# A change to a kernel

A Trainium2 kernel in raw Bass. Each change is traced through the code before it is run; then its result is given, and at the end why.

## The inputs

From the reference program:

~~~python
D_MODEL = 2048
BATCH = 1
SEQ = 512
DEPTH = 2
CHUNK = 64
HEAD_DIM = 64
D_MIX = D_MODEL
A_HEADS = (D_MIX // 2) // HEAD_DIM
A_WIDTH = A_HEADS * HEAD_DIM
A_LEFT_CHUNKS = 8
A_BAND = (A_LEFT_CHUNKS + 1) * CHUNK
MAX_REL_DIST = 128
B_HEADS = (D_MIX - A_WIDTH) // HEAD_DIM
B_WIDTH = B_HEADS * HEAD_DIM
B_KV_HEADS = max(1, B_HEADS // 8)
B_KV_WIDTH = B_KV_HEADS * HEAD_DIM
B_WINDOW = 128
B_BAND_CHUNKS = max(1, B_WINDOW // CHUNK)
B_BAND = B_BAND_CHUNKS * CHUNK
ROPE_THETA = 10000.0
EPS = 1e-6
NEG = -1e30
COL_SIZES = [A_WIDTH, A_WIDTH, A_WIDTH, A_WIDTH, B_WIDTH, B_KV_WIDTH, B_KV_WIDTH, B_WIDTH]
D_IN = sum(COL_SIZES)
SPLITS = [int(v) for v in np.cumsum(COL_SIZES)[:-1]]
kernel_name = "hybrid_chunked_relbias_swa_sink_gated"
_drawn_inputs = setup_inputs
def setup_inputs(seed: int = 0) -> dict:
    key = jax.random.key(seed)
    ks = jax.random.split(key, 8)
    x = jax.random.normal(ks[0], (BATCH, SEQ, D_MODEL), jnp.float32)
    norm_g = 1.0 + 0.02 * jax.random.normal(ks[1], (DEPTH, D_MODEL), jnp.float32)
    w_in = jax.random.normal(ks[2], (DEPTH, D_MODEL, D_IN), jnp.float32) * (D_MODEL ** -0.5)
    a_rel_bias = 0.1 * jax.random.normal(ks[3], (DEPTH, A_HEADS, 2 * MAX_REL_DIST + 1), jnp.float32)
    b_sinks = 0.5 * jax.random.normal(ks[4], (DEPTH, B_HEADS), jnp.float32)
    w_out = jax.random.normal(ks[5], (DEPTH, D_MIX, D_MODEL), jnp.float32) * (D_MIX ** -0.5)
    final_norm_g = 1.0 + 0.02 * jax.random.normal(ks[6], (D_MODEL,), jnp.float32)
    return {"x": x, "norm_g": norm_g, "w_in": w_in, "a_rel_bias": a_rel_bias,
            "b_sinks": b_sinks, "w_out": w_out, "final_norm_g": final_norm_g}
def setup_inputs(seed=0):
    import zlib
    import numpy as np
    out = dict(_drawn_inputs(seed))
    spreads = {}
    factors = {'norm_g': 8.0, 'a_rel_bias': 8.0, 'b_sinks': 8.0, 'final_norm_g': 2.79}
    for name, (base, spread) in spreads.items():
        noise = np.random.default_rng([zlib.crc32(name.encode()), seed]).standard_normal(out[name].shape)
        drawn = base * np.exp(spread * noise) if base else spread * noise
        out[name] = __import__('jax').numpy.asarray(drawn.astype(out[name].dtype))
    for name, factor in factors.items():
        out[name] = (out[name] * factor).astype(out[name].dtype)
    return out
~~~

## The kernel

This version passes the check below. Parts that the changes do not touch are left out, as marked.

~~~python
from contextlib import ExitStack
import numpy as np
import concourse.bass as bass
from concourse import mybir
F32 = mybir.dt.float32
F32R = mybir.dt.float32r
ALU = mybir.AluOpType
ACT = mybir.ActivationFunctionType
P = 128
SEQ = 512
D_MODEL = 2048
DEPTH = 2
HEAD_DIM = 64
CHUNK = 64
# ... lines 15 to 20 left out
SCALE = HEAD_DIM ** -0.5
NEG = -1e30
LOWEST = 3.0e38
KT = D_MODEL // P
QT = SEQ // P
PAIRS = A_WIDTH // P
PTS = 4
KC = KT // PTS
A_SLOTS = 4 * PAIRS
IN_TILES = (4 * A_WIDTH + 2 * B_WIDTH + 2 * KV_WIDTH) // P
OUT_TILES = D_MODEL // P
TILES = IN_TILES + OUT_TILES
W_PAD = 2
E_A = 8
E_B = 4
E_LAYER = PAIRS * (E_A + E_B)
V_LAYER = PAIRS + 1
ROPES = PAIRS + 1
# ... lines 39 to 44 stand in the diff
VECTOR_OUT = [k for k in range(KT) if k not in POOL_OUT]
EXT = 640
PT_STEP = 384
PT_B = 896
PT_COLS = 2 * PT_B
N_CONST = 5
def trunk(nc, xT, w, rb, sinks, gains, cos, sin, eye, flip, ext, xs, out):
    with ExitStack() as ctx:
        def sb(name, shape, dt=F32):
            return ctx.enter_context(nc.sbuf_tensor(name, shape, dt))
        def bank(name):
            return ctx.enter_context(nc.psum_tensor(name, [P, SEQ], F32))
        def sem(name):
            return ctx.enter_context(nc.semaphore(name))
        act_hi = sb("act_hi", [P, KT, SEQ], F32R)
        act_lo = sb("act_lo", [P, KT, SEQ], F32R)
        xy = sb("xy", [P, KT, SEQ])
        w_raw = sb("w_raw", [P, 2, KT * P])
        w_hi = sb("w_hi", [P, 2, KT * P], F32R)
        w_lo = sb("w_lo", [P, 2, KT * P], F32R)
        strips = sb("strips", [P, 2, SEQ])
        q_st = sb("q_st", [P, 2, SEQ], F32R)
        k_hi2 = sb("k_hi2", [P, 2, SEQ], F32R)
        k_lo2 = sb("k_lo2", [P, 2, SEQ], F32R)
        v_st = sb("v_st", [P, 1536], F32R)
        pt_hi = sb("pt_hi", [P, PT_COLS], F32R)
        pt_lo = sb("pt_lo", [P, PT_COLS], F32R)
# ... lines 72 to 77 stand in the diff
        flip_sb = sb("flip_sb", [P, P])
        ones_sb = sb("ones_sb", [P, P])
        mask_b = sb("mask_b", [P, 192])
        gain_sb = sb("gain_sb", [P, (DEPTH + 1) * KT])
        nsink = sb("nsink", [P, DEPTH * 2 * PAIRS])
        psink = sb("psink", [P, DEPTH * 2 * PAIRS])
        psink_now = sb("psink_now", [P, 2])
        nsink_now = sb("nsink_now", [P, 2])
        eps_sb = sb("eps_sb", [P, 1])
        nmax = sb("nmax", [P, 2, 2])
        psum_e = sb("psum_e", [P, 2, 2])
        sink_e = sb("sink_e", [P, 2, 2])
        denom = sb("denom", [P, 2, 2])
        rden = sb("rden", [P, 2, 2])
        t_q, t_k, t_sw, t_ot, t_gate, t_graw, t_cos = (temp[:, i, :] for i in range(7))
        t_v = t_q
        res = [t_q, t_k]
        sq = [t_sw, t_ot]
        acc = [t_graw, t_gate]
# ... lines 97 to 100 left out
        ps_s = [bank("ps_s0"), bank("ps_s1")]
        ps_t = [bank("ps_t0"), bank("ps_t1")]
        ps_o = [bank("ps_o0"), bank("ps_o1")]
        const_in = sem("const_in")
# ... lines 105 to 111 left out
        x_ready = sem("x_ready")
# ... lines 113 to 121 left out
        sq_done = sem("sq_done")
        sq_even_done = sem("sq_even_done")
        nsink_set = sem("nsink_set")
# ... lines 125 to 131 stand in the diff
        q_done = sem("q_done")
        k_hi_done = sem("k_hi_done")
        k_done = sem("k_done")
# ... lines 135 to 159 left out
        out_made = [sem("out_made0"), sem("out_made1")]
# ... lines 161 to 169 left out
        def pair_a(L, a):
            return L * (2 * PAIRS) + a
# ... lines 172 to 187 left out
        def turned_views(kind, pt, ps, e):
            if kind == "a":
                i = e % QT
                first = pt[:, i * P:(i + 1) * P]
# ... lines 192 to 194 left out
            first = e // 2 * PT_B
# ... lines 196 to 201 left out
        def _(sp):
# ... lines 203 to 211 left out
            def load_residual(L, j, par):
                sp.dma_start(res[par], xs[bass.ds(L * (KT * P) + j * P, P), :]).then_inc(res_in[par], 16)
            def store_x(L, j):
                with sp.If(L < DEPTH - 1):
                    sp.wait_ge(x_ready, L * KT + (j + (KT + 1)))
                    sp.dma_start(xs[bass.ds(L * (KT * P) + (j + KT) * P, P), :], xy_tile(j)).then_inc(x_stored, 16)
            sp.dma_start(w_raw[:, 0, :], w[0]).then_inc(w_in[0], 16)
            sp.dma_start(gain_sb[:, :], gains).then_inc(gains_in, 16)
# ... lines 220 to 225 left out
            sp.dma_start(psink[:, :], sink_rows).then_inc(const_in, 16)
            for dst, src in ((cos_sb, cos), (sin_sb, sin), (eye_sb, eye), (flip_sb, flip)):
                sp.dma_start(dst[:, :], src).then_inc(const_in, 16)
            for c in range(X_DMAS):
                sp.wait_ge(x_in[c], 16)
                sp.sem_inc(x_ready, n)
            with sp.Fori(0, DEPTH) as L:
# ... lines 233 to 235 left out
                with sp.If(L < 1):
                    sp.dma_start(xs[0:D_MODEL, :], xT).then_inc(x_stored, 16)
# ... lines 238 to 251 left out
                sp.wait_ge(x_stored, L * (16 * OUT_TILES) + 16)
# ... lines 253 to 256 left out
                with sp.Fori(1, OUT_TILES // 2) as o:
                    for s in range(2):
                        sp.wait_ge(x_ready, L * KT + (o * 2 + (s + KT - 1)))
# ... lines 260 to 264 left out
            for k in range(KT):
                if k in POOL_OUT:
                    sp.wait_ge(out_made[1], POOL_OUT.index(k) + 1)
                else:
                    sp.wait_ge(out_made[0], VECTOR_OUT.index(k) + 1)
                sp.dma_start(out[k * P:(k + 1) * P, :], xy[:, k, :]).then_inc(out_stored, 16)
            sp.wait_ge(out_stored, 16 * KT)
            sp.wait_ge(x_stored, 16 + (DEPTH - 1) * 16 * OUT_TILES)
        @block.tensor
        def _(pe):
# ... lines 275 to 280 left out
            def project(T, s, pt, ks=None, ready=None, ps=None, count=False):
                ps = ps_proj[s % 2] if ps is None else ps
                pe.wait_ge(w_lo_done, T * PTS + (s * PTS + pt + 1))
                for k in (range(pt * KC, (pt + 1) * KC) if ks is None else ks):
# ... lines 285 to 287 left out
                    mm = product(ps[:, :], s, k, k == 0, last)
                    if last:
                        mm.then_inc(proj_done, 1)
                if count:
                    mm.then_inc(rows_done, 1)
            def wait_bank(T, s):
                pe.wait_ge(proj_free, T + (s - 1))
            def turn_v(v):
                pe.wait_ge(proj_free, v)
                for t in range(QT):
                    mm = pe.transpose(ps_o[0][:, t * P:(t + 1) * P], t_v[:, t * P:(t + 1) * P], eye_sb[:, :])
                mm.then_inc(v_turned, 1)
# ... lines 300 to 311 left out
            def turn_a(e0, e):
                i = e % QT
                pe.wait_ge(normed, e0 + (e + 1))
                if e >= 2:
                    pe.wait_ge(pt_done, e0 + (e - 1))
                for kt in range(i + 1):
                    mm = pe.transpose(ps_t[e % 2][:, kt * P:(kt + 1) * P], probs[:, e % 2, kt * P:(kt + 1) * P],
                                      flip_sb[:, :])
                mm.then_inc(turned, 1)
            def values_a(v, e0, h):
                if h == 0:
                    pe.wait_ge(v_done, v + 1)
                pe.wait_ge(pt_done, e0 + (h + 1) * QT)
                for kt in range(QT):
                    for part in (pt_hi, pt_lo):
                        mm = pe.matmul(ps_o[h][:, kt * P:SEQ], a_v[:, kt, h * P:(h + 1) * P],
                                       part[:, kt * (PT_STEP + P):kt * PT_STEP + SEQ],
                                       start=(kt == 0 and part is pt_hi), stop=(kt == QT - 1 and part is pt_lo))
                mm.then_inc(o_done, 1)
            def scores_b(g, v, e0, e, kv):
# ... lines 332 to 337 left out
                for i in (2 * j, 2 * j + 1):
# ... lines 339 to 343 left out
                    mm = pe.matmul(dst, qs, k_lo2[:, kv, keys], start=False, stop=True)
                mm.then_inc(s_done, 1)
            def turn_b(e0, e):
                j = e % 2
                pe.wait_ge(normed, e0 + (e + 1))
                if e >= 2:
                    pe.wait_ge(pt_done, e0 + (e - 1))
                c = 0
                for i in (2 * j, 2 * j + 1):
                    for half in range(2):
                        if i == 0 and half == 0:
                            continue
                        src = (i % 2) * 256 + half * P
                        mm = pe.transpose(ps_t[e % 2][:, c:c + P], probs[:, e % 2, src:src + P], eye_sb[:, :])
                        c += P
                mm.then_inc(turned, 1)
            def values_b(v, e0, h, kv):
# ... lines 361 to 363 left out
                for kt in range(QT):
                    n = min(256, SEQ - kt * P)
                    for part in (pt_hi, pt_lo):
                        mm = pe.matmul(ps_o[h][:, kt * P:kt * P + n], b_v[:, kv, kt, h * 64:h * 64 + P],
                                       part[:, h * PT_B + kt * 256:h * PT_B + kt * 256 + n], start=(kt == 0 and part is pt_hi),
                                       stop=(kt == QT - 1 and part is pt_lo), skip_group_check=True)
                mm.then_inc(o_done, 1)
            def attend(att, p):
                if att is None:
                    return
                kind, g, v, e0, kv = att
# ... lines 375 to 387 stand in the diff
                        scores_b(g, v, e0, p, kv)
            def unit(T, slots, att, last_is_v):
                for s in range(slots):
                    wait_bank(T, s)
                    for pt in range(PTS):
                        p = s * PTS + pt
                        attend(att, p)
                        if last_is_v and p == 1:
# ... lines 396 to 405 stand in the diff
            with pe.Fori(0, DEPTH) as L:
                T = tile0(L)
                for s in range(4):
# ... lines 409 to 419 stand in the diff
                unit(T + (A_SLOTS + 4), 2, att_b(L, 0, 0), True)
                with pe.Fori(2, PAIRS // 2 + 1) as u:
                    unit(T + (u * 2 + (A_SLOTS + 2)), 2, att_b(L, u - 1, 0), False)
                with pe.Fori(PAIRS // 2 + 1, PAIRS) as u:
                    unit(T + (u * 2 + (A_SLOTS + 2)), 2, att_b(L, u - 1, 1), False)
                O = T + IN_TILES
# ... lines 426 to 428 left out
                wait_bank(O, 0)
                for pt in range(PTS):
                    attend(last_att, pt)
                    for k in range(pt % 2 * 8, min(pt % 2 * 8 + 8, KT - 1)):
                        dst, wh, wl = ps_proj[0][:, :], w_hi[:, 0, k * P:(k + 1) * P], w_lo[:, 0, k * P:(k + 1) * P]
                        if pt < 2:
                            if k % KC == 0:
                                pe.wait_ge(w_lo_done, O * PTS + (k // KC + 1))
# ... lines 437 to 439 left out
                        else:
                            y_ready(k)
                            mm = pe.matmul(dst, wh, act_lo[:, k, :], start=False, stop=False)
                mm.then_inc(part_done, 1)
                wait_bank(O, 1)
                for pt in range(PTS):
                    attend(last_att, PTS + pt)
                    project(O, 1, pt, ks=[k for k in range(pt * KC, (pt + 1) * KC) if k < KT - 1])
                for s in range(2):
                    project(O, s, PTS - 1, ks=[KT - 1], ready=y_ready if s == 0 else None)
                with pe.Fori(1, OUT_TILES // 2) as o:
                    for s in range(2):
                        wait_bank(O + o * 2, s)
# ... lines 453 to 458 stand in the diff
                return nc.scalar.activation(dst, src, ACT.Copy, scale=scale)
            def split_w(T, s, c, part=None):
                if c == 0:
                    act.wait_ge(w_in[s % 2], T * 8 + ((s - s % 2) * 8 + 16))
                if part is not None and c == 0:
                    act.wait_ge(part_done, part + 1)
                if c == (0 if part is None else PTS - 1):
                    act.wait_ge(proj_done, T + s)
                copy(w_hi[:, s % 2, chunk(c)], w_raw[:, s % 2, chunk(c)]).then_inc(w_hi_done, 1)
            def hi_v_a(v):
                act.wait_ge(v_turned, v + 1)
                copy(v_st[:, 0:1024].rearrange("p (t r c) -> p t r c", t=QT, c=64)[:, :, 0::3, :],
                     ps_o[0][:, :].rearrange("p (t r c) -> p t r c", t=QT, c=64)).then_inc(v_hi_done, 1)
            def hi_v_b(v):
                act.wait_ge(v_turned, v + 1)
                for kv in range(2):
                    src = ps_o[0][:, :].rearrange("p (t r c) -> p t r c", t=QT, c=64)[:, :, kv, :]
                    copy(b_v[:, kv, :, 0:64], src)
                    last = copy(b_v[:, kv, :, 128:192], src)
                last.then_inc(v_hi_done, 1)
            def hi_q(src_ready, g, reverse):
                src_ready()
                for h in range(2):
                    rows = slice(64 * h, 64 * h + 64)
                    dst = q_st[rows, h, :].rearrange("p (t c) -> p t c", t=QT)
                    src = t_q[rows, :].rearrange("p (t c) -> p t c", t=QT)
                    last = copy(dst, src[:, :, ::-1] if reverse else src, scale=SCALE)
                last.then_inc(q_hi_done, 1)
            def hi_k(src_ready):
                src_ready()
                for h in range(2):
                    for half in range(2):
                        last = copy(k_hi2[64 * half:64 * half + 64, h, :], t_k[64 * h:64 * h + 64, :])
                last.then_inc(k_hi_done, 1)
            def swap(T, s, src):
                act.wait_ge(proj_free, T + (s + 1))
                for r in range(4):
                    last = copy(t_sw[32 * r:32 * r + 32, :], src[32 * (r ^ 1):32 * (r ^ 1) + 32, :])
                last.then_inc(swapped, 1)
            def hi_p(kind, g, e0, e):
                if kind == "a" and e == QT:
                    act.wait_ge(o_done, g * 2 + 1)
                act.wait_ge(turned, e0 + (e + 1))
                dst, src = turned_views(kind, pt_hi[:, :], ps_t[e % 2], e)
                copy(dst, src).then_inc(pt_hi_done, 1)
            def softmax_a(e0, e, other):
# ... lines 505 to 511 left out
                copy(row, row, scale=rden[:, e % 2, 0:1]).then_inc(normed, 1)
            def softmax_b(e0, e, other):
# ... lines 514 to 521 left out
                other()
                act.wait_ge(rden_done, e0 + (e + 1))
                for t in range(2):
                    last = copy(rows[t], rows[t], scale=rden[:, e % 2, t:t + 1])
                last.then_inc(normed, 1)
            def half_out(g, h):
                act.wait_ge(o_done, g * 2 + (h + 1))
                copy(t_ot[64 * h:64 * h + 64, :], ps_o[h][64 - 64 * h:128 - 64 * h, :]).then_inc(o_half, 1)
            def gate(T, s, g):
                act.wait_ge(proj_free, T + (s + 1))
# ... lines 532 to 540 stand in the diff
                    (softmax_a if kind == "a" else softmax_b)(e0, p, other)
# ... lines 542 to 549 stand in the diff
                    for pt in range(PTS):
                        p = s * PTS + pt
                        attend(att, p, lambda: split_w(T, s + 1, pt))
                        if p == 1 and last == "va":
                            hi_v_a(att[2])
                        if p == 1 and last == "vb":
                            hi_v_b(att[2])
                        if p == 1 and att is not None:
                            gate(T, -4 if att[0] == "a" or last == "vb" else -1, att[1])
# ... lines 559 to 566 stand in the diff
                if kind == "b0":
                    if p == 8:
                        swap(T, 1, t_q)
                    if p == 10:
                        hi_q(lambda: act.wait_ge(rope_done, L * ROPES + 1), g, False)
                    if p == 12:
                        swap(T, 2, t_k)
                    if p == 14:
                        hi_k(lambda: act.wait_ge(rope_done, L * ROPES + 2))
                if kind == "b":
                    if p == 4:
                        swap(T, 0, t_q)
                    if p == 6:
# ... lines 580 to 586 stand in the diff
            act.wait_ge(w_in[0], 16)
            for c in range(PTS):
                copy(w_hi[:, 0, chunk(c)], w_raw[:, 0, chunk(c)]).then_inc(w_hi_done, 1)
            with act.Fori(0, DEPTH) as L:
                T = tile0(L)
                for k in range(KT):
# ... lines 593 to 596 left out
                    act.wait_ge(x_ready, L * KT + (k + 1))
                    nc.scalar.activation(act_hi[:, k, :], xy[:, k, :], ACT.Copy,
                                         scale=gain_sb[:, bass.ds(L * KT + k, 1)]).then_inc(h_hi_done, 1)
                for s in range(4):
                    for pt in range(PTS):
# ... lines 602 to 610 stand in the diff
                                    act.wait_ge(acc_done[1], j // 2)
                                nc.scalar.activation(sq[1], xy[:, j, :], ACT.Square).then_inc(sq_done, 2)
                with act.Fori(1, PAIRS) as u:
                    unit(T + u * 4, L, 4, att_a(L, u - 1), "va", ("a", pair_a(L, u), None))
                unit(T + A_SLOTS, L, 4, att_a(L, PAIRS - 1), "va", ("b0", pair_b(L, 0), None))
# ... lines 616 to 622 left out
                O = T + IN_TILES
                att = att_b(L, PAIRS - 1, 1)
                def hi_y(k):
                    if k % KC == 0 and k // KC < PTS - 1:
                        act.wait_ge(rows_done, L * ROWS_LAYER + (ROWS_LAYER // 2 + k // KC + 1))
                    if k == KT - KC:
                        act.wait_ge(proj_done, O + 1)
# ... lines 630 to 664 stand in the diff
                if scale is None:
                    return nc.vector.tensor_tensor(dst, src, hi, ALU.subtract)
                return nc.vector.scalar_tensor_tensor(out=dst, in0=src, scalar=scale, in1=hi, op0=ALU.mult,
                                                      op1=ALU.subtract)
            def split_w(T, s, c):
                dve.wait_ge(w_hi_done, T * PTS + (s * PTS + c + 1))
                low(w_lo[:, s % 2, chunk(c)], w_raw[:, s % 2, chunk(c)],
                    w_hi[:, s % 2, chunk(c)].bitcast(F32)).then_inc(w_lo_done, 1)
            def take(T, s, dst, scale=1.0, ps=None):
                dve.wait_ge(proj_done, T + (s + 2))
                nc.vector.scalar_tensor_tensor(out=dst, in0=(ps or ps_proj[s % 2])[:, :], scalar=scale, in1=rstd[:, :],
                                               op0=ALU.mult, op1=ALU.mult).then_inc(proj_free, 1)
            def lo_q(g, reverse):
                dve.wait_ge(q_hi_done, g + 1)
                for h in range(2):
                    own, other = slice(64 * h, 64 * h + 64), slice(64 - 64 * h, 128 - 64 * h)
                    dst = q_st[other, h, :].rearrange("p (t c) -> p t c", t=QT)
                    hi = q_st[own, h, :].bitcast(F32).rearrange("p (t c) -> p t c", t=QT)
                    src = t_q[own, :].rearrange("p (t c) -> p t c", t=QT)
                    last = low(dst, src[:, :, ::-1] if reverse else src, hi, SCALE)
                last.then_inc(q_done, 1)
            def lo_k(v):
                dve.wait_ge(k_hi_done, v + 1)
                for h in range(2):
                    own = slice(64 * h, 64 * h + 64)
                    for half in range(2):
                        last = low(k_lo2[64 * half:64 * half + 64, h, :], t_k[own, :], k_hi2[own, h, :].bitcast(F32))
                last.then_inc(k_done, 1)
# ... lines 693 to 698 left out
            def lo_v_b(v):
                dve.wait_ge(v_hi_done, v + 1)
                for kv in range(2):
                    last = low(b_v[:, kv, :, 64:128],
                               ps_o[0][:, :].rearrange("p (t r c) -> p t r c", t=QT, c=64)[:, :, kv, :],
                               v_st[:, :].bitcast(F32).rearrange("p (g t c) -> p g t c", g=2, t=QT)[:, kv, :, 0:64])
                last.then_inc(v_done, 1)
            def bias_a(v, i0, e0, e):
# ... lines 707 to 711 left out
                nc.vector.tensor_tensor_reduce(
                    out=probs[:, e % 2, 0:n], in0=ps_s[e % 2][:, 0:n], in1=strips[:, e // QT, SEQ - n:SEQ],
                    scale=-1.0, scalar=LOWEST, op0=ALU.add, op1=ALU.min,
                    accum_out=nmax[:, e % 2, 0:1]).then_inc(biased, 1)
            def bias_b(e0, e):
# ... lines 717 to 719 left out
                for t in range(2):
                    c0 = P if 2 * j + t == 0 else CHUNK
                    cols = slice(t * 256 + c0, t * 256 + 256)
                    last = nc.vector.tensor_tensor_reduce(
                        out=probs[:, e % 2, cols], in0=ps_s[e % 2][:, cols], in1=mask_b[:, c0 - CHUNK:192],
                        scale=-1.0, scalar=nsink_now[:, h:h + 1], op0=ALU.add, op1=ALU.min,
                        accum_out=nmax[:, e % 2, t:t + 1])
                last.then_inc(biased, 1)
            def invert(kind, e0, e, b_steps):
                dve.wait_ge(exp_done, e0 + (e + 1))
                if kind == "a":
                    nc.vector.reciprocal(rden[:, e % 2, 0:1], psum_e[:, e % 2, 0:1]).then_inc(rden_done, 1)
                else:
# ... lines 733 to 735 left out
                    nc.vector.reciprocal(rden[:, e % 2, :], denom[:, e % 2, :]).then_inc(rden_done, 1)
            def lo_p(kind, e0, e):
                dve.wait_ge(pt_hi_done, e0 + (e + 1))
                dst, src = turned_views(kind, pt_lo[:, :], ps_t[e % 2], e)
                hi, _ = turned_views(kind, pt_hi[:, :].bitcast(F32), ps_t[e % 2], e)
                low(dst, src, hi).then_inc(pt_done, 1)
# ... lines 742 to 758 left out
            def take_sinks(L, b):
                col = (L * PAIRS + b) * 2
                nc.vector.tensor_copy(nsink_now[:, :], nsink[:, bass.ds(col, 2)]).then_inc(sink_copied, 1)
                nc.vector.tensor_copy(psink_now[:, :], psink[:, bass.ds(col, 2)]).then_inc(sink_copied, 1)
# ... lines 763 to 776 stand in the diff
                    if h == 1:
                        gated(g, tile)
                other()
                if p < steps:
                    invert(kind, e0, p, (L * PAIRS + ab) * E_B)
            def duties(T, L, p, nxt):
                kind, g, v, b = nxt
# ... lines 784 to 795 stand in the diff
                        lo_q(g, True)
                    if p == 12:
                        take(T, 2, t_k)
# ... lines 799 to 810 stand in the diff
                if kind == "b":
                    if p == 6:
                        lo_q(g, False)
                        take_sinks(L, b)
            def unit(T, L, slots, att, ab, tile, last, nxt):
                for s in range(slots):
                    for pt in range(PTS):
                        p = s * PTS + pt
                        if p == 0 and last in ("va", "vb"):
# ... lines 820 to 825 stand in the diff
                        if p == 1:
                            if last == "va":
                                lo_v_a(att[2])
                            if last == "vb":
# ... lines 830 to 832 left out
                        duties(T, L, p, nxt)
            def residual(L, j, half, par, n):
                dve.wait_ge(proj_done, n + 2)
                dve.wait_ge(res_in[par], (L * (OUT_TILES // 2) + half) * 16 + 16)
                nc.vector.tensor_tensor(xy_tile(j), ps_proj[par][:, :], res[par], ALU.add
                                        ).then_inc(x_ready, 1)
                dve.wait_ge(x_ready, L * KT + (KT + 1 + j))
                dve.sem_inc(proj_free, 1)
            def sum_odd(L, j, half):
                dve.wait_ge(sq_done, L * KT + (j + 1))
# ... lines 843 to 853 stand in the diff
            nc.vector.memset(mask_b[0:64, 0:128], 0.0).then_inc(const_set, 1)
            nc.vector.memset(mask_b[64:P, 64:192], 0.0).then_inc(const_set, 1)
            nc.vector.memset(mask_b[0:64, 128:192], NEG).then_inc(const_set, 1)
            nc.vector.memset(mask_b[64:P, 0:64], NEG).then_inc(const_set, 1)
            nc.vector.memset(strips[64:P, :, SEQ - CHUNK:SEQ], NEG).then_inc(const_set, 1)
            for c in range(PTS):
                split_w(0, 0, c)
            with dve.Fori(0, DEPTH) as L:
                T = tile0(L)
                for k in range(KT):
                    dve.wait_ge(h_hi_done, L * KT + (k + 1))
                    low(act_lo[:, k, :], xy[:, k, :], act_hi[:, k, :].bitcast(F32),
                        gain_sb[:, bass.ds(L * KT + k, 1)]).then_inc(h_lo_done, 1)
# ... lines 867 to 874 stand in the diff
                        with dve.If(L < 1):
                            dve.wait_ge(rb_in, 16)
                            far = bass.AP(tensor=ext_sb.tensor, offset=ext_sb.offset + (EXT - REL),
                                          ap=[list(ext_sb.ap[0]), [0, EXT - REL]])
                            nc.vector.tensor_copy(ext_sb[:, 0:EXT - REL], far).then_inc(ext_made, 1)
# ... lines 880 to 886 stand in the diff
                with dve.Fori(1, PAIRS) as u:
                    unit(T + u * 4, L, 4, att_a(L, u - 1), u - 1, u - 1, "va", ("a", pair_a(L, u), L * V_LAYER + u, None))
                unit(T + A_SLOTS, L, 4, att_a(L, PAIRS - 1), PAIRS - 1, PAIRS - 1, "va",
                     ("b0", pair_b(L, 0), L * V_LAYER + PAIRS, 0))
# ... lines 891 to 899 left out
                O = T + IN_TILES
# ... lines 901 to 905 left out
                for p in range(2 * PTS):
                    if p < PTS:
                        other = (lambda: None) if p == 0 else (lambda: split_w(O, 1, p - 1))
                    else:
                        other = (lambda: None) if p == PTS else (lambda: split_w(O, 2, p - PTS - 1))
# ... lines 911 to 928 stand in the diff
                            for pt in range(PTS):
                                if pt == 0:
                                    residual(L, o * 2 + (s - 1), o + (s - 1), 1 - s, O + (o * 2 + (s - 1)))
                                split_w(O + o * 2, s + 1, pt)
                                if pt == 1 and s == 0:
                                    sum_odd(L + 1, o * 2 - 1, o - 1)
                    if first:
                        body(1)
                    else:
# ... lines 938 to 948 stand in the diff
            def sum_even(L, j, half):
                pool.wait_ge(sq_done, L * KT + (j + 1))
                if isinstance(half, int) and half == 0:
                    carry_wait(pool)
                    nc.gpsimd.tensor_copy(acc[0], sq[0]).then_inc(acc_done[0], 1)
                else:
                    pool.wait_ge(acc_done[0], L * (KT // 2) + half)
                    nc.gpsimd.tensor_tensor(acc[0], acc[0], sq[0], ALU.add).then_inc(acc_done[0], 1)
            def rope(n, src, r):
                pool.wait_ge(proj_free, n + 1)
                nc.gpsimd.tensor_tensor(t_cos, src, cos_sb[:, :], ALU.mult).then_inc(rope_cos, 1)
# ... lines 960 to 962 left out
                nc.gpsimd.tensor_tensor(src, t_cos, t_sw, ALU.add).then_inc(rope_done, 1)
            for j in range(0, KT, 2):
                pool.wait_ge(x_in[j * X_DMAS // KT], 16)
                dst = acc[0] if j == 0 else sq[0]
                if j >= 4:
                    pool.wait_ge(acc_done[0], j // 2)
                last = nc.gpsimd.tensor_tensor(dst, xy[:, j, :], xy[:, j, :], ALU.mult)
                if j == 0:
                    last.then_inc(acc_done[0], 1)
                else:
                    last.then_inc(sq_even_done, 1)
                    pool.wait_ge(sq_even_done, j // 2)
                    pool.wait_ge(acc_done[0], j // 2)
                    nc.gpsimd.tensor_tensor(acc[0], acc[0], sq[0], ALU.add).then_inc(acc_done[0], 1)
            pool.wait_ge(ext_made, 1)
            pool.dma_start(ext, ext_sb[:, :]).then_inc(ext_out, 16)
            pool.wait_ge(const_in, 16 * N_CONST)
            with pool.Fori(0, DEPTH) as L:
                B = tile0(L) + A_SLOTS
                rope(B + 1, t_q, L * ROPES)
                rope(B + 2, t_k, L * ROPES + 1)
                pool.wait_ge(turned, step_b(L, 0))
                carry_wait(pool)
                for c in (0, 256):
                    last = nc.gpsimd.memset(probs[:, :, c:c + CHUNK], 0.0)
                last.then_inc(pads_zero, 1)
                with pool.Fori(1, PAIRS) as b:
                    rope(B + (b * 2 + 2), t_q, L * ROPES + (b + 1))
                for k in range(0, KT, 2):
                    pool.wait_ge(y_hi_done, L * KT + (k + 1))
                    nc.gpsimd.tensor_tensor(act_lo[:, k, :], xy[:, k, :], act_hi[:, k, :].bitcast(F32),
                                            ALU.subtract).then_inc(y_lo_done[0], 1)
# ... lines 995 to 1001 stand in the diff
def tables():
    f32 = np.float32
    inv = f32(1.0) / (f32(ROPE_THETA) ** (np.arange(0, HEAD_DIM, 2, dtype=f32) / f32(HEAD_DIM)))
# ... lines 1005 to 1020 left out
def kernel(**inputs):
# ... lines 1022 to 1025 left out
    for layer in range(DEPTH):
        for n in range(TILES):
            src = (w_in[layer][:, tile_columns()[n]:tile_columns()[n] + P] if n < IN_TILES
# ... lines 1029 to 1052 left out
~~~

## The check

Each version is built for the chip and then run in the instruction-level simulator with its race detector on. The run must end, and the outputs must be finite and agree with the reference within bounds. A version can fail by a data race, a semaphore race, a deadlock, NaN or inf, wrong values, a read of memory that it has not written, or a refusal by the build. The simulator fills memory that was never written with NaN and refuses most reads of bytes that still belong to an earlier tile.

## Change 1, to the kernel above

~~~diff
--- before.py
+++ after.py
@@ -39,6 +39,8 @@
 ROWS_LAYER = 2 * (PAIRS - 1) * (PTS - 1)
 PV_A = (6, 11)
 PV_B = (5, 7)
+TURN_A = tuple(range(2, 2 + E_A))
+TURN_B = (2, 3, 5, 6)
 N_SET = 7
 X_DMAS = 8
 POOL_OUT = [2, 5, 8, 11, 14]
@@ -72,6 +74,7 @@
         probs = sb("probs", [P, 2, SEQ])
         temp = sb("temp", [P, 7, SEQ])
         rstd = sb("rstd", [P, SEQ])
+        r_cols = sb("r_cols", [P, QT])
         cos_sb = sb("cos_sb", [P, SEQ])
         sin_sb = sb("sin_sb", [P, SEQ])
         eye_sb = sb("eye_sb", [P, P])
@@ -125,7 +128,10 @@
         acc_done = [sem("acc_done0"), sem("acc_done1")]
         ms_done = sem("ms_done")
         sqrt_done = sem("sqrt_done")
+        root_done = sem("root_done")
+        spread_done = sem("spread_done")
         rstd_done = sem("rstd_done")
+        last_rstd_done = sem("last_rstd_done")
         tanh_done = sem("tanh_done")
         gate_done = sem("gate_done")
         q_hi_done = sem("q_hi_done")
@@ -375,13 +381,13 @@
                 if kind == "a":
                     if p in PV_A:
                         values_a(v, e0, PV_A.index(p))
-                    if 2 <= p < 2 + E_A:
-                        turn_a(e0, p - 2)
+                    if p in TURN_A:
+                        turn_a(e0, TURN_A.index(p))
                     if p < E_A:
                         scores_a(g, v, e0, p)
                 else:
-                    if 2 <= p < 2 + E_B:
-                        turn_b(e0, p - 2)
+                    if p in TURN_B:
+                        turn_b(e0, TURN_B.index(p))
                     if p in PV_B:
                         values_b(v, e0, PV_B.index(p), kv)
                     if p < E_B:
@@ -396,10 +402,21 @@
                             turn_v(T)
                         project(T, s, pt, count=slots == 2 and s == 1 and pt < PTS - 1)
             def mean_square(L):
-                for par in range(2):
-                    pe.wait_ge(acc_done[par], L * (KT // 2) + KT // 2)
-                pe.matmul(ps_s[0][:, :], ones_sb[:, :], acc[0], start=True, stop=False)
-                pe.matmul(ps_s[0][:, :], ones_sb[:, :], acc[1], start=False, stop=True).then_inc(ms_done, 1)
+                for t in range(QT):
+                    for part, (src, ready, count) in enumerate(((acc[0], acc_done[0], L * (KT // 2) + KT // 2),
+                                                                (acc[1], acc_done[1], L * (KT // 2 - 1) + (KT // 2 - 1)),
+                                                                (sq[1], sq_done, L * KT + KT))):
+                        if t == 0:
+                            pe.wait_ge(ready, count)
+                        mm = pe.matmul(ps_s[0][:, t:t + 1], src[:, t * P:(t + 1) * P], ones_sb[:, 0:1],
+                                       start=part == 0, stop=part == 2)
+                mm.then_inc(ms_done, 1)
+            def spread(L, ps):
+                pe.wait_ge(root_done, L + 1)
+                for t in range(QT):
+                    mm = pe.matmul(ps[:, t * P:(t + 1) * P], r_cols[:, t:t + 1].to_broadcast([P, P]), eye_sb[:, :],
+                                   start=True, stop=True)
+                mm.then_inc(spread_done, 1)
             pe.sem_inc(proj_done, 1)
             pe.sem_inc(rows_done, PTS - 1)
             pe.wait_ge(const_set, N_SET)
@@ -409,11 +426,13 @@
                     if s == 3:
                         wait_bank(T, s)
                     for pt in range(PTS):
+                        if s == 2 and pt == 1:
+                            spread(L, ps_s[1])
                         project(T, s, pt, ready=(lambda k: pe.wait_ge(h_lo_done, L * KT + (k + 1))) if s == 0 else None,
                                 ps=ps_o[0] if s == 2 else None)
                     if s == 1:
                         mean_square(L)
-                pe.wait_ge(const_in, 16 * N_CONST)
+                        pe.wait_ge(const_in, 16 * N_CONST)
                 with pe.Fori(1, PAIRS) as u:
                     unit(T + u * 4, 4, att_a(L, u - 1), True)
                 unit(T + A_SLOTS, 4, att_a(L, PAIRS - 1), True)
@@ -453,6 +472,8 @@
                         for pt in range(PTS):
                             project(O + o * 2, s, pt, count=s == 1 and pt < PTS - 1)
             mean_square(DEPTH)
+            spread(DEPTH, ps_s[1])
+            spread(DEPTH, ps_t[0])
         @block.scalar
         def _(act):
             def copy(dst, src, scale=1.0):
@@ -532,9 +553,9 @@
                 nc.scalar.activation(t_gate, t_graw, ACT.Tanh).then_inc(tanh_done, 1)
             def attend(att, p, other=lambda: None):
                 kind, g, v, e0, kv = att
-                steps, pv = (E_A, PV_A) if kind == "a" else (E_B, PV_B)
-                if 2 <= p < 2 + steps:
-                    hi_p(kind, g, e0, p - 2)
+                steps, turn, pv = (E_A, TURN_A, PV_A) if kind == "a" else (E_B, TURN_B, PV_B)
+                if p in turn:
+                    hi_p(kind, g, e0, turn.index(p))
                 if p in pv:
                     half_out(g, pv.index(p))
                 if p < steps:
@@ -542,8 +563,8 @@
                 else:
                     other()
             def square(L, j, half, par):
-                act.wait_ge(x_ready, (L + 1) * KT + (j + 1))
-                act.wait_ge(acc_done[par], (L + 1) * (KT // 2) + half)
+                act.wait_ge(x_ready, L * KT + (j + 1))
+                act.wait_ge(acc_done[par], L * (KT // 2 - par) + half)
                 nc.scalar.activation(sq[par], xy_tile(j), ACT.Square).then_inc(sq_done, 1)
             def unit(T, L, slots, att, last, nxt):
                 for s in range(slots):
@@ -559,8 +580,8 @@
                         duties(T, L, p, nxt)
             def duties(T, L, p, nxt):
                 kind, g, v = nxt
-                if kind == "a":
-                    if p == 8:
+                if kind in ("a", "a_first"):
+                    if p == (8 if kind == "a" else 10):
                         hi_q(lambda: act.wait_ge(proj_free, T + 2), g, True)
                     if p == 13:
                         hi_k(lambda: act.wait_ge(proj_free, T + 3))
@@ -580,7 +601,7 @@
                         hi_q(lambda: act.wait_ge(rope_done, v), g, False)
             def root(L):
                 act.wait_ge(ms_done, L + 1)
-                nc.scalar.activation(rstd[:, :], ps_s[0][:, :], ACT.Sqrt, scale=1.0 / D_MODEL,
+                nc.scalar.activation(r_cols[:, :], ps_s[0][:, 0:QT], ACT.Sqrt, scale=1.0 / D_MODEL,
                                      bias=eps_sb[:, 0:1]).then_inc(sqrt_done, 1)
             act.wait_ge(const_set, N_SET)
             act.wait_ge(gains_in, 16)
@@ -602,9 +623,11 @@
                         p = s * PTS + pt
                         if p == 2 * PTS:
                             root(L)
-                        duties(T, L, p, ("a", pair_a(L, 0), None))
+                        duties(T, L, p, ("a_first", pair_a(L, 0), None))
                         split_w(T, s + 1, pt)
                     if s == 0:
+                        with act.If(L > 0):
+                            square(L, KT - 1, KT // 2 - 1, 1)
                         with act.If(L < 1):
                             for j in range(1, KT, 2):
                                 if j >= 3:
@@ -630,35 +653,38 @@
                     if k in (0, KT - 2, KT - 1):
                         act.wait_ge(y_done, pair_b(L, PAIRS - 1) + {0: -1, KT - 2: 0, KT - 1: 1}[k])
                     copy(act_hi[:, k, :], xy[:, k, :]).then_inc(y_hi_done, 1)
-                for k in range(8):
-                    hi_y(k)
+                def hi_ys(first, last):
+                    for k in range(first, last):
+                        hi_y(k)
+                hi_ys(0, 8)
                 for p in range(2 * PTS):
                     if p < PTS:
-                        other = (lambda: None) if p == 0 else (lambda: split_w(O, 1, p - 1))
+                        other = (lambda: hi_ys(8, 10)) if p == 0 else (lambda: split_w(O, 1, p - 1))
                     else:
                         other = (lambda: None) if p == PTS else (lambda: split_w(O, 2, p - PTS - 1, L))
                     attend(att, p, other)
                     if p == 0:
-                        for k in range(8, KT - 1):
-                            hi_y(k)
+                        hi_ys(10, KT - 1)
                     if p == 1:
                         gate(O, -1, att[1])
                     if p == PTS - 1:
                         split_w(O, 1, PTS - 1)
                 hi_y(KT - 1)
                 split_w(O, 2, PTS - 1, L)
-                square(L, 0, 0, 0)
+                square(L + 1, 0, 0, 0)
                 with act.Fori(1, OUT_TILES // 2) as o:
                     for s in range(2):
                         for pt in range(PTS):
                             split_w(O + o * 2, s + 1, pt)
                             if pt == 0:
-                                square(L, o * 2 + (s - 1), o + (s - 1), 1 - s)
-                square(L, OUT_TILES - 1, OUT_TILES // 2 - 1, 1)
-            root(DEPTH)
+                                square(L + 1, o * 2 + (s - 1), o + (s - 1), 1 - s)
             for k in POOL_OUT:
                 nc.scalar.activation(xy[:, k, :], xy[:, k, :], ACT.Copy,
                                      scale=gain_sb[:, DEPTH * KT + k:DEPTH * KT + k + 1]).then_inc(gained, 1)
+            square(DEPTH, OUT_TILES - 1, OUT_TILES // 2 - 1, 1)
+            root(DEPTH)
+            act.wait_ge(spread_done, DEPTH + 2)
+            copy(rstd[:, :], ps_t[0][:, :]).then_inc(last_rstd_done, 1)
         @block.vector
         def _(dve):
             def low(dst, src, hi, scale=None):
@@ -763,14 +789,14 @@
                 dve.wait_ge(sink_copied, col + 2)
             def attend(att, p, L, ab, tile, other=lambda: None):
                 kind, g, v, e0, kv = att
-                steps, pv = (E_A, PV_A) if kind == "a" else (E_B, PV_B)
+                steps, turn, pv = (E_A, TURN_A, PV_A) if kind == "a" else (E_B, TURN_B, PV_B)
                 if p < steps:
                     if kind == "a":
                         bias_a(v, L * PAIRS + ab, e0, p)
                     else:
                         bias_b(e0, p)
-                if 2 <= p < 2 + steps:
-                    lo_p(kind, e0, p - 2)
+                if p in turn:
+                    lo_p(kind, e0, turn.index(p))
                 if p in pv:
                     h = pv.index(p)
                     sum_halves(g, h, tile)
@@ -784,12 +810,15 @@
                 if p == PTS and kind in ("a", "b0"):
                     take(T, 0, t_graw, 0.5)
                 if kind == "a_first":
-                    if p == 8:
+                    if p == 9:
                         dve.wait_ge(ext_out, 16)
                         take(T, 0, t_graw, 0.5)
+                        take(T, 1, t_q)
+                        lo_q(g, True)
                     if p == 12:
                         take(T, 2, t_k, ps=ps_o[0])
-                    kind = "a" if p != 12 else None
+                    if p == 13:
+                        lo_k(v)
                 if kind == "a":
                     if p == 8:
                         take(T, 1, t_q)
@@ -799,12 +828,8 @@
                     if p == 13:
                         lo_k(v)
                 if kind == "b0":
-                    if p == 8:
-                        take(T, 1, t_q)
                     if p == 10:
                         lo_q(g, False)
-                    if p == 12:
-                        take(T, 2, t_k)
                     if p == 14:
                         lo_k(v)
                         take_sinks(L, b)
@@ -820,6 +845,10 @@
                             take(T, -1, t_v)
                         if p == PTS and nxt[0] == "b":
                             take(T, 0, t_q)
+                        if p == 8 and nxt[0] == "b0":
+                            take(T, 1, t_q)
+                        if p == 12 and nxt[0] == "b0":
+                            take(T, 2, t_k)
                         attend(att, p, L, ab, tile, lambda: split_w(T, s + 1, pt))
                         if p == 0 and last == "g":
                             take(T, -1, t_graw, 0.5)
@@ -843,11 +872,14 @@
                 if isinstance(half, int) and half == 0:
                     nc.vector.tensor_copy(acc[1], sq[1]).then_inc(acc_done[1], 1)
                 else:
-                    dve.wait_ge(acc_done[1], L * (KT // 2) + half)
+                    dve.wait_ge(acc_done[1], L * (KT // 2 - 1) + half)
                     nc.vector.tensor_tensor(acc[1], acc[1], sq[1], ALU.add).then_inc(acc_done[1], 1)
             def invert_root(L):
                 dve.wait_ge(sqrt_done, L + 1)
-                nc.vector.reciprocal(rstd[:, :], rstd[:, :]).then_inc(rstd_done, 1)
+                nc.vector.reciprocal(r_cols[:, :], r_cols[:, :]).then_inc(root_done, 1)
+            def take_rstd(L):
+                dve.wait_ge(spread_done, L + 1)
+                nc.vector.tensor_copy(rstd[:, :], ps_s[1][:, :]).then_inc(rstd_done, 1)
                 dve.wait_ge(rstd_done, L + 1)
             nc.vector.memset(ones_sb[:, :], 1.0).then_inc(const_set, 1)
             nc.vector.memset(eps_sb[:, :], EPS).then_inc(const_set, 1)
@@ -867,8 +899,10 @@
                 for s in range(4):
                     for pt in range(PTS):
                         p = s * PTS + pt
-                        if p == 2 * PTS:
+                        if p == 8:
                             invert_root(L)
+                        if p == 9:
+                            take_rstd(L)
                         duties(T, L, p, ("a_first", pair_a(L, 0), L * V_LAYER, None))
                         split_w(T, s + 1, pt)
                     if s == 0:
@@ -880,7 +914,7 @@
                             dve.wait_ge(const_in, 16 * N_CONST)
                             nc.vector.tensor_scalar(nsink[:, :], psink[:, :], -1.0, None, ALU.mult).then_inc(nsink_set, 1)
                             dve.wait_ge(nsink_set, 1)
-                            for j in range(1, KT, 2):
+                            for j in range(1, KT - 2, 2):
                                 sum_odd(0, j, j // 2)
                 dve.wait_ge(x_stored, L * (16 * OUT_TILES) + 16)
                 carry_wait(dve)
@@ -911,18 +945,18 @@
                     attend(att, p, L, PAIRS - 1, 2 * PAIRS - 1, other)
                     if p == 0:
                         take(O, -1, t_graw, 0.5)
+                    if p == 1:
                         for k in range(8):
                             lo_y(k)
-                    if p == 1:
+                    if p == 2:
                         for k in range(8, KT - 1):
                             lo_y(k)
-                    if p == 2:
                         gate(att[1])
                     if p == PTS - 1:
                         split_w(O, 1, PTS - 1)
                 lo_y(KT - 1)
+                residual(L, 0, 0, 0, O)
                 split_w(O, 2, PTS - 1)
-                residual(L, 0, 0, 0, O)
                 for first in (True, False):
                     def body(o):
                         for s in range(2):
@@ -938,11 +972,11 @@
                         with dve.Fori(2, OUT_TILES // 2) as o:
                             body(o)
                 residual(L, OUT_TILES - 1, OUT_TILES // 2 - 1, 1, O + (OUT_TILES - 1))
-                sum_odd(L + 1, OUT_TILES - 1, OUT_TILES // 2 - 1)
             invert_root(DEPTH)
+            dve.wait_ge(spread_done, DEPTH + 1)
             for k in VECTOR_OUT:
                 nc.vector.scalar_tensor_tensor(out=xy[:, k, :], in0=xy[:, k, :],
-                                               scalar=gain_sb[:, DEPTH * KT + k:DEPTH * KT + k + 1], in1=rstd[:, :],
+                                               scalar=gain_sb[:, DEPTH * KT + k:DEPTH * KT + k + 1], in1=ps_s[1][:, :],
                                                op0=ALU.mult, op1=ALU.mult).then_inc(out_made[0], 1)
         @block.gpsimd
         def _(pool):
@@ -995,7 +1029,7 @@
                 sum_even(L + 1, 0, 0)
                 with pool.Fori(1, OUT_TILES // 2) as o:
                     sum_even(L + 1, o * 2, o)
-            pool.wait_ge(rstd_done, DEPTH + 1)
+            pool.wait_ge(last_rstd_done, 1)
             for i, k in enumerate(POOL_OUT):
                 pool.wait_ge(gained, i + 1)
                 nc.gpsimd.tensor_tensor(xy[:, k, :], xy[:, k, :], rstd[:, :], ALU.mult).then_inc(out_made[1], 1)
~~~

### Trace

Step 1, hunks in order.
- TURN_A = 2..9 and TURN_B = (2, 3, 5, 6) replace `2 <= p < 2 + steps` on PE, ACT and DVE.
- `r_cols` [P, 4] F32 and semaphores root_done, spread_done, last_rstd_done are new.
- mean_square writes `ps_s[0][:, t:t+1]` from acc[0], acc[1], sq[1]. spread writes a whole bank from r_cols and eye_sb. The const_in wait moves to after s == 1.
- PE runs spread at s == 2, pt == 1 into ps_s[1], and twice at the end (ps_s[1], ps_t[0]).
- ACT: square counts change, a_first hi_q moves to p 10, root writes r_cols, square 15 moves to the next layer, hi_y is split, the final gains go first, and rstd comes from ps_t[0].
- DVE: the a_first takes move to p 9, b0 takes move ahead of attend, sum_odd drops j = 15, and invert_root, take_rstd, lo_y, residual 0 and the final multiply change.
- Pool waits last_rstd_done.

Step 2, arithmetic and operand legality. A matmul computes `lhsT.T @ rhs`. With lhsT `src[:, t*P:(t+1)*P]` and rhs a ones column, out[m, 0] is the sum over features for token t*128+m. spread gives out[m, n] = sum_k r_cols[k, t]*eye[k, n] = r_cols[n, t] on every row m, which is the old rstd layout. Does `start` at t = 1 damage column 0? The Trainium skill's PSUM page says the flag clears bits and not data; each group of three ends before the next starts, so columns 0..3 stay. A stationary step of 0 is an ordinary free-dim step. The final DVE op has one PSUM tensor (ps_s[1]) beside SBUF xy, within the one-PSUM-input limit.

Step 3, who writes eye_sb before spread? SP loads it under const_in, and `pe.wait_ge(const_in, 16 * N_CONST)` now stands after mean_square at s == 1, before s == 2, pt == 1. SP issues those loads before its layer loop. Closed.

Step 4, odd sums at L = 0. ACT squares j = 1, 3, .., 15, each +2 on sq_done, ending at 16. For j = 15 ACT waits acc_done[1] >= 7. DVE `range(1, KT - 2, 2)` runs j = 1..13, seven increments; the last waits sq_done 14 and acc_done[1] 6. PE asks acc_done[0] 8, acc_done[1] 7, sq_done 16. sq[1] then holds tile 15, not yet in acc[1]: counted once.

Step 5, later layers. After layer 0, squares j = 0..14 raise sq_done to 31; square(1, 15, 7, 1) at s == 0 of L = 1 raises it to 32 = 1*16+16. Its waits are x_ready 32 (16 loaded plus 16 residuals) and acc_done[1] 1*7+7 = 14; DVE sum_odd for o = 1..7 gives 7+7 = 14. A middle trip: o = 3, s = 0 is j = 5, half = 2, wait 7+2; DVE's halves 0 and 1 have made 9. For par 0 the wait is 8L+half, as before. At DEPTH: acc_done 24 and 21, sq_done 48. All met.

Step 6, can sq[1] (t_ot) change under PE's third matmul? Its next writer is half_out, which waits o_done, posted by PE after mean_square. acc[0] is t_graw: `take(T, 0, t_graw, 0.5)` now follows take_rstd, hence spread, hence ms_done. acc[1] is t_gate, written by a Tanh in a later unit. xy tile 15, once residual has written it, is next rewritten only by the attention output or, at the end, by DVE after sqrt_done, which follows square 15 on ACT's FIFO.

Step 7, cycle search in the first unit. PE finishes s = 1 and mean_square; splits for T+2 were issued at s = 1. ACT p = 8: root waits ms_done L+1. DVE p = 8: invert_root waits sqrt_done, then split_w(T, 3, 0) waits ACT's split, which needs proj_done T+3, i.e. tile T+1. PE runs pt 0 of tile T+2, then spread waits root_done. DVE p = 9 waits spread_done. DVE then takes T and T+1 and enters lo_q, which waits q_hi_done. ACT's hi_q is at p = 10, behind only split_w(T, 3, 1), which needs nothing from DVE; hi_q's proj_free T+2 is met by those two takes. No ring. PE's wait_bank(T, 3) = T+2 is met too.

Step 8, reuse of new storage. root(L) rewrites r_cols after ms_done L+1, and PE's spread of layer L-1 precedes that in program order. DVE's reciprocal waits sqrt_done; PE waits root_done. ps_s[1] had DVE bias readers in the last attention; DVE's root_done follows them. PE next writes ps_s[1] as scores; the q and k for it come from DVE work after take_rstd, though the wait lines in scores_a are left out. rstd in the layers is now written and read by DVE, with `dve.wait_ge(rstd_done, L + 1)` between.

Step 9, TURN_B. PE p = 2, 3 turns e = 0, 1 ahead of scores 2, 3; p = 5, 6 turns 2, 3. At p = 5 values h = 0 needs e = 0, 1, whose lo_p ran at p = 2, 3; at p = 7 h = 1 needs e = 3, done at p = 6. turn e = 2 waits pt_done e0+1, e = 3 waits e0+2. ACT and DVE use the same tuple, so turned, pt_hi_done and pt_done stay in step. The last attention has p = 0..7, so 6 is reached.

Step 10, b0 takes. At p = 8 tile T+1 needs proj_done T+3, finished by PE at p = 7; at p = 12 tile T+2 finished at p = 11. Old t_v in t_q was consumed before DVE passed lo_v_a. proj_free still rises in tile order: 0 at p 4, 1 at 8, 2 at 12.

Step 11, output phase. hi_ys(8, 10) inside softmax_b waits a rows_done count posted by PE before O, so it cannot hang on the softmax. DVE p = 1 and 2 call lo_y for 0..7 and 8..14; PE wants the low parts at pt 2 and pt 3, after the scores of those steps. residual 0 ahead of split_w(O, 2, 3): tile O needs splits of O and O+1 and lo_y(15), all earlier. SP's residual load order is partly left out; the printed lines show no dependence on that split.

Step 12, the end. spread_done is 2 after the layers, 3 then 4 after the two final calls; DVE waits 3, ACT waits 4. ACT's rstd write follows DVE's last take through root_done. Pool waits last_rstd_done, then gained. The gains for tiles 2..14 run after square(14), whose x_ready wait covers them, and xs is not stored in the last layer. ACT reads ps_t[0] while DVE reads ps_s[1]: different banks.

Step 13, space. Printed SBUF tensors come to about 211,750 bytes per partition against about 212,800; the 16 bytes for r_cols (32 if padded) fit. ext_sb stands in unseen lines and is unchanged.

Step 14, weighing. No step leaves a fault. The riskiest new access is the held sq[1] read by PE across the layer boundary, closed by the `(sq[1], sq_done, L * KT + KT)` wait. Residual doubt lies in left-out waits and in `L > 0` and the broadcast stationary operand being accepted by the builder. The forecast is a pass.

Verdict before the run: it passes the check (chance of passing: 81 in 100).

### Result

The version passed the check.

## Why change 1 passed

A near version failed with a data race:

~~~text
PsumBankConflict: PSUM bank conflict (core 0): Activation READ(ps_s1) and the earlier DVE READ(ps_s1) both use PSUM bank 3, partitions 0-31, and nothing orders them: the earlier instruction is DVE instruction #2034 and engine Activation is only synchronized with DVE instructions through #2023.
[cut]
~~~

From that version to this one:

~~~diff
--- before.py
+++ after.py
@@ -412,8 +412,8 @@
                                        start=part == 0, stop=part == 2)
                 mm.then_inc(ms_done, 1)
-            def spread(L):
+            def spread(L, ps):
                 pe.wait_ge(root_done, L + 1)
                 for t in range(QT):
-                    mm = pe.matmul(ps_s[1][:, t * P:(t + 1) * P], r_cols[:, t:t + 1].to_broadcast([P, P]), eye_sb[:, :],
+                    mm = pe.matmul(ps[:, t * P:(t + 1) * P], r_cols[:, t:t + 1].to_broadcast([P, P]), eye_sb[:, :],
                                    start=True, stop=True)
                 mm.then_inc(spread_done, 1)
@@ -428,5 +428,5 @@
                     for pt in range(PTS):
                         if s == 2 and pt == 1:
-                            spread(L)
+                            spread(L, ps_s[1])
                         project(T, s, pt, ready=(lambda k: pe.wait_ge(h_lo_done, L * KT + (k + 1))) if s == 0 else None,
                                 ps=ps_o[0] if s == 2 else None)
@@ -473,5 +473,6 @@
                             project(O + o * 2, s, pt, count=s == 1 and pt < PTS - 1)
             mean_square(DEPTH)
-            spread(DEPTH)
+            spread(DEPTH, ps_s[1])
+            spread(DEPTH, ps_t[0])
         @block.scalar
         def _(act):
@@ -683,6 +684,6 @@
             square(DEPTH, OUT_TILES - 1, OUT_TILES // 2 - 1, 1)
             root(DEPTH)
-            act.wait_ge(spread_done, DEPTH + 1)
-            copy(rstd[:, :], ps_s[1][:, :]).then_inc(last_rstd_done, 1)
+            act.wait_ge(spread_done, DEPTH + 2)
+            copy(rstd[:, :], ps_t[0][:, :]).then_inc(last_rstd_done, 1)
         @block.vector
         def _(dve):
~~~

The weakest place is the last step of the kernel. After `spread`, DVE's eleven output multiplies read the spread root straight from PSUM through `in1=ps_s[1][:, :]`, while ACT copies the same values to `rstd` for Pool. Both wait only on `spread_done`, so nothing orders one reader against the other.

In the near version ACT's line was `copy(rstd[:, :], ps_s[1][:, :])` after `DEPTH + 1`. The message names an Activation read of ps_s1 and the earlier DVE READ(ps_s1), instruction #2034, in bank 3, with Activation synchronized only through #2023. These are very likely that copy and one of the output multiplies; the message prints no source line.

This version spreads twice, `spread(DEPTH, ps_s[1])` and `spread(DEPTH, ps_t[0])`. ACT waits `DEPTH + 2` and reads `ps_t[0]`; DVE waits `DEPTH + 1` and reads `ps_s[1]`. Each is a [P, SEQ] F32 tensor from `bank`, 2 KiB per partition and so a whole bank, which puts the two reads in two banks. The count holds: two layer spreads, then 3 and 4. Old readers of `ps_t[0]` are behind `root_done`, which follows ACT's `sqrt_done` and DVE's queue.

The rule comes from the message, and the Trainium skill's PSUM page agrees: two engines reading one bank and quadrant at once collide, reads against reads included.

On a chip. No chip run of this version is shown, and a pass in the simulator leaves that open.

The trace in hindsight. Step 12 decided it: it counted `spread_done` to 3 and 4 and ended with "ACT reads ps_t[0] while DVE reads ps_s[1]: different banks". Recounted: `sq_done` 16, 31, 32 and 48, `acc_done` 24 and 21, and the wait of 7+2 in the middle trip all hold. Step 14 gave first place to the held `sq[1]`, while the near version broke in step 12's place. Step 12 did not trace the old readers of `ps_t[0]`; `root_done` covers them. Steps 8 and 11 leaned on left-out lines (`scores_a`, the body of `lo_y`, SP's residual loads). The pass settles the builder doubts about `L > 0` and the broadcast stationary operand.

To carry over. When a change makes an engine read a PSUM result in place instead of a copy in SBUF, list every other engine reading that bank in the same stretch: two unordered readers of one bank and quadrant conflict just as a reader and a writer do.
